# A change to a kernel

A Trainium2 kernel in Tile. Each change is traced through the code before it is run; then its result is given, and at the end why.

## The inputs

From the reference program:

~~~python
D_MODEL = 1024
BATCH = 1
SEQ = 256
DEPTH = 2
DN_HEADS = 8
DN_DK = 64
DN_DV = 64
DN_CHUNK = 64
CONV_W = 4
DN_QKV = DN_HEADS * (2 * DN_DK + DN_DV)
NSA_HEADS = 8
NSA_GROUPS = 2
NSA_HPG = NSA_HEADS // NSA_GROUPS
NSA_DH = 64
CMP_LEN = 32
CMP_STRIDE = 16
SEL_LEN = 64
SEL_TOP = 16
WINDOW = 512
NSA_Q_BLOCK = 64
ROPE_THETA = 10000.0
FFN_DIM = 3584
N_EXPERTS = 8
TOP_K = 2
EPS = 1e-6
NEG = -1e30
FORCE = 1e6
SPLIT_SIZES = (
    DN_QKV,
    DN_HEADS * DN_DV,
    DN_HEADS,
    DN_HEADS,
    NSA_HEADS * NSA_DH,
    NSA_GROUPS * NSA_DH,
    NSA_GROUPS * NSA_DH,
    NSA_GROUPS * NSA_DH,
    NSA_GROUPS * NSA_DH,
    NSA_GROUPS * NSA_DH,
    NSA_GROUPS * NSA_DH,
    3 * NSA_HEADS,
    2 * D_MODEL,
)
P_IN = sum(SPLIT_SIZES)
kernel_name = 'hybrid_deltanet_nsa_moe_adaln_trunk'
~~~

The reference program's inputs, by name, type and shape:

~~~text
x: float32 [1, 256, 1024]
c: float32 [1, 1024]
positions: int32 [1, 256]
w_ada: float32 [2, 1024, 6144]
b_ada: float32 [2, 6144]
norm_mix: float32 [2, 1024]
norm_ffn: float32 [2, 1024]
w_in: float32 [2, 1024, 5416]
conv_w: float32 [2, 4, 1536]
a_log: float32 [2, 8]
dt_bias: float32 [2, 8]
dn_norm: float32 [2, 64]
cmp_pos: float32 [2, 2, 32, 64]
w_cmp1: float32 [2, 2, 2048, 64]
w_cmp2: float32 [2, 2, 64, 64]
q_norm: float32 [2, 64]
k_norm: float32 [2, 3, 64]
w_oa: float32 [2, 512, 1024]
w_ob: float32 [2, 512, 1024]
w_out: float32 [2, 1024, 1024]
w1_dense: float32 [1, 1024, 3584]
w3_dense: float32 [1, 1024, 3584]
w2_dense: float32 [1, 3584, 1024]
w_router: float32 [1, 1024, 8]
w1_moe: float32 [1, 8, 1024, 3584]
w3_moe: float32 [1, 8, 1024, 3584]
w2_moe: float32 [1, 8, 3584, 1024]
~~~

## The kernel

This version passes the check below. Parts that the changes do not touch are left out, as marked.

~~~python
import math
from contextlib import ExitStack
import numpy as np
import concourse.bass as bass
import concourse.tile as tile
from concourse import mybir
F32 = mybir.dt.float32
F32R = mybir.dt.float32r
I32 = mybir.dt.int32
AF = mybir.ActivationFunctionType
OP = mybir.AluOpType
AX = mybir.AxisListType
P = 128
D = 1024
KT = 8
RAWS = 4
SPL = 3
SPLM = 1
RAWM = 2
QTAG = (("pj", "dn", "ns"), ("dn", "ns", "pj"))
NPE = (4, 4, 0, 2)
S = 256
NT = 2
PIN = 5416
FF = 3584
NE = 8
EPS = 1e-6
NEG = -1e30
MAGIC = 1597463007.0
BIGR = 12582912.0
O_Z, O_B, O_MG = 1536, 2048, 3368
NSA_W = O_MG - O_B
C_B, C_A, C_Q, C_CK, C_CV, C_SK, C_SV, C_WK, C_WV, C_NG = 0, 8, 16, 528, 656, 784, 912, 1040, 1168, 1296
# ... lines 34 to 40 left out
    ex = (np.arange(0, 64, 2, dtype=np.float32) / np.float32(64)).astype(np.float32)
# ... lines 42 to 73 left out
_, COFF = const_table()
NCONST = sum(n for _, n in COFF.values())
def trunk(ctx, tc, A, out, dbg=None, stop=None):
    nc = tc.nc
    dbg = dbg or (lambda name, ap: None)
    pool = lambda name, bufs=1, **k: ctx.enter_context(tc.tile_pool(name=name, bufs=bufs, **k))
    cst = pool("cst")
    raws = pool("raws")
    spl = pool("spl")
    act = pool("act")
    big = pool("big")
    BIG = ("L0", "L0b", "L1", "qk", "ge", "mg0")
    NSA = ("mt", "UU", "taba", "tabb", "tabca", "tabcb", "kT", "zb", "kd", "pr", "pT")
    cur = {}
    def bank(tag, name="ps"):
        if tag == "mi":
            seq["mi"] = seq.get("mi", -1) + 1
            tag = ("no", "pj", "pj")[seq["mi"] % 3]
        return cur["psum"].tile([P, 512], F32, tag=tag, name=name, bufs=cur["bufs"][tag])
    def psum_pool(name, **bufs):
        assert sum(bufs.values()) == 8
        es_ = ExitStack()
        cur["psum"] = es_.enter_context(tc.tile_pool(name=name, bufs=1, space=bass.MemoryType.PSUM))
        cur["bufs"] = bufs
        return es_
    mm = nc.tensor.matmul
    V, SC, G = nc.vector, nc.scalar, nc.gpsimd
    ct = cst.tile([P, NCONST], F32, name="ct")
    NC0 = 2 * P + 64
    nc.scalar.dma_start(ct[:, 0:NC0], A["consts"][:, 0:NC0])
    C = {k: ct[:, o:o + n] for k, (o, n) in COFF.items()}
    ident = C["ident"]
    ones = C["ones"]
    def tr(out_, in_, k=P):
        return nc.tensor.transpose(out_, in_, ident[:k, :k])
    def bc(ap, shape):
        return ap.to_broadcast(shape)
    def rsq(src, n, scale, name, post):
        ha = cst.tile([P, n], F32, tag=f"rsq_a{n}", name=name + "a", bufs=2)
        y = cst.tile([P, n], F32, tag=f"rsq_y{n}", name=name + "y", bufs=2)
        u = cst.tile([P, n], F32, tag=f"rsq_u{n}", name=name + "u", bufs=2)
# ... lines 115 to 117 left out
        V.tensor_scalar(u.bitcast(I32), ha.bitcast(I32), 1, None, op0=OP.logical_shift_right)
        V.tensor_scalar(y.bitcast(I32), u.bitcast(I32), -1.0, MAGIC - 2.0 ** 22, op0=OP.mult, op1=OP.add)
        V.tensor_tensor(u, y, y, op=OP.mult)
        V.scalar_tensor_tensor(u, u, -1.0, ha, op0=OP.mult, op1=OP.mult)
        V.scalar_tensor_tensor(u, u, 5.0 / 3, u, op0=OP.add, op1=OP.mult)
        V.scalar_tensor_tensor(y, u, 1.25, y, op0=OP.add, op1=OP.mult)
        V.tensor_tensor(u, y, y, op=OP.mult)
        V.scalar_tensor_tensor(u, u, -2.25, ha, op0=OP.mult, op1=OP.mult)
        V.scalar_tensor_tensor(y, u, 1.5, y, op0=OP.add, op1=OP.mult)
# ... lines 127 to 130 left out
    ini = es0.enter_context(tc.tile_pool(name="init", bufs=1))
    r1 = ini.tile([P, P], F32, name="r1")
    r2 = ini.tile([P, P], F32, name="r2")
    r3 = ini.tile([P, P], F32, name="r3")
    rc = ini.tile([8, P], F32, name="rc")
    xtok = ini.tile([P, NT, D], F32, name="xtok")
# ... lines 137 to 143 left out
    posi = cst.tile([P, 3], I32, name="posi")
    vb = cst.tile([P, 2, 272], F32, name="vb")
# ... lines 146 to 149 left out
    cols = cst.tile([P, 3, P], F32, name="cols")
    pt = bank("dn", "pcol")
    cact = cst.tile([P, 8], F32, name="cact")
    tr(pt[:, 0:8], rc, 8)
    SC.activation(cact, pt[:, 0:8], AF.Exp, scale=-1.0)
    V.tensor_scalar(cact, cact, 1.0, None, op0=OP.add)
# ... lines 156 to 163 left out
    xT = cst.tile([P, KT, S], F32, name="xT")
    acc = act.tile([P, NT, D], F32, tag="acc", name="acc")
    wr = cst.tile([P, KT, NE], F32, name="wr")
    def slot_raw(name):
        more = cur.get("raw") or []
        i = seq["load"] = seq.get("load", -1) + 1
        i %= RAWS + len(more)
        if i < RAWS:
            return raws.tile([P, 2048], F32, tag="raw", name=name, bufs=RAWS)
        pl_, tag = more[i - RAWS]
        return pl_.tile([P, 2048], F32, tag=tag, name=name, bufs=1)
    def load(src, k, n, name, per=0):
        per = per or min(k, 2048 // n // 4 * 4)
        rs = []
        for k0 in range(0, k, per):
            r = slot_raw(name)
            m = min(per, k - k0)
            r = r[:, :m * n].rearrange("p (k n) -> p k n", k=m)
            nc.sync.dma_start(r, src[:, k0:k0 + m])
            rs.append(r)
        return lambda k_, n_=None: rs[k_ // per][:, k_ % per] if n_ is None else rs[k_ // per][:, k_ % per:k_ % per + n_]
    seq = {"split": 0}
    def split(src, shape, name):
# ... lines 187 to 193 left out
        hi = pl_.tile([P, 1072], F32R, tag="hi" + tag, name=name + "h", bufs=n)
        lo = pl_.tile([P, 1072], F32R, tag="lo" + tag, name=name + "l", bufs=n)
        n = int(np.prod(shape))
        hi, lo = hi[:, :n], lo[:, :n]
# ... lines 198 to 202 left out
        cur["last"] = eng.tensor_tensor(lo, src, hi.bitcast(F32), op=OP.subtract).ins
        return hi, lo
    def mm3(o, w, x, start, stop):
        mm(o, w[0], x[0], start=start, stop=False, skip_group_check=True)
        mm(o, w[0], x[1], start=False, stop=False, skip_group_check=True)
        mm(o, w[1], x[0], start=False, stop=stop, skip_group_check=True)
    modc = [cst.tile([P, 48], F32, name=f"modc{l}") for l in range(2)]
    pend = []
    def ada(l, o, tag="pj", npe=0, turn=False):
        w = load(A["w_ada"][l][:, o:o + 512].rearrange("(k p) n -> p k n", p=P), KT, 512, f"ada{l}_{o}")
        acc = cur["tmp"].tile([P, 512], F32, tag="adacc", name=f"adacc{l}_{o}", bufs=2)
# ... lines 214 to 223 left out
    def flush():
        if not pend:
            return
        l, o, acc, tag, pa, turn = pend.pop()
# ... lines 228 to 231 left out
        if turn:
            red = cst.tile([P, 16], F32, tag="red", name="red", bufs=2)
            for i in range(2):
                tt = cur["tmp"].tile([P, S], F32, tag="ht", name="adat", bufs=3)
# ... lines 236 to 244 left out
    def norm_start(name, tag="dn", gather=False):
        pss = bank(tag, "pss")
        kept = []
        def add(k):
            sq = cur["tmp"].tile([P, S], F32, tag="ht", name=name + "s", bufs=3)
# ... lines 250 to 261 left out
        add.sums = pss
        return add
    def norm_scale(sums, name):
        return rsq(sums[:, 0:NT], 2, 1.0 / D, name + "r", None)
    def norm_bc(r, tag="dn"):
        pb = bank(tag, "pb")
        for t in range(NT):
            tr(pb[:, t * P:(t + 1) * P], bc(r[:, t:t + 1], [P, P]))
        return pb
    def norm_mod(l, which, name, pb, part=None):
        sh, sc_ = (0, 8) if which == 0 else (24, 32)
        w = (n_mix if which == 0 else n_ffn)[:, l * 8:l * 8 + 8]
        if not part:
            cur["am"] = cst.tile([P, 8], F32, tag="am", name=name + "am", bufs=2)
            cur["hx"] = (act.tile([P, KT, S], F32R, tag="hh", name=name + "h"),
                         act.tile([P, KT, S], F32R, tag="hl", name=name + "l"))
# ... lines 278 to 282 left out
        last = None
        for k in (*ks, None):
            if k is not None:
                s_ = modc[l][:, sh + k:sh + k + 1]
                f = cur["tmp"].tile([P, S], F32, tag="ht", name=name + "f", bufs=3)
# ... lines 288 to 293 left out
        return hh, hl
    def chunk_b(raw, x, c0=0, kk=KT, tag="pj", pb=None, ks=None):
        pb = bank(tag, "pj") if pb is None else pb
        for k4 in ks or range(0, kk, 4):
            hi, lo = split(raw(k4, 4)[:, :, c0:c0 + 256], (4, 256), "w")
            for k in range(4):
                for j in range(2):
                    c = slice(j * P, (j + 1) * P)
                    mm3(pb[:, j * S:(j + 1) * S], (hi[:, k, c], lo[:, k, c]), (x[0][:, k4 + k], x[1][:, k4 + k]),
                        start=(k4 + k == 0 and j == 0), stop=k4 + k == kk - 1)
        return pb
    def chunk_t(pb, raw, x, n, ks):
        for k4 in ks:
            hi, lo = split(raw(k4, 4), (4, n), "wn")
            for k in range(4):
                kt = k4 + k
                for t in range(NT):
                    s = slice(t * P, (t + 1) * P)
                    o = pb[t][:, 0:n]
                    mm(o, x[0][:, kt, s], hi[:, k], start=kt == 0, stop=False)
                    mm(o, x[0][:, kt, s], lo[:, k], start=False, stop=False)
                    mm(o, x[1][:, kt, s], hi[:, k], start=False, stop=kt == KT - 1)
    def win_cols(l, c0, n, k0=0):
        f = load(A["w_in"][l][k0 * P:, c0:c0 + n].rearrange("(k p) n -> p k n", p=P), KT - k0, n, f"win{l}_{c0}")
        return lambda k_, n_=None: f(k_ - k0, n_)
    def win_half(l, c0, n):
        return load(A["w_in"][l][0:D // 2, c0:c0 + n].rearrange("(k p) n -> p k n", p=P), 4, n, f"win{l}_{c0}")
    cs = cst.tile([P, 2, 3, 32], F32, name="cs")
    csf = cs.rearrange("p a t n -> p (a t n)")
    lg = csf[:, 0:24].rearrange("p (t e) -> p t e", e=8)
    before = csf[:, 24:88].rearrange("p (e o) -> p e o", e=8)
    gfr = (ct[:, COFF["los"][0]:COFF["los"][0] + 512], vb.rearrange("p l n -> p (l n)")[:, 0:512])
    def tables():
        posf = cst.tile([P, 3], F32, name="posf")
        G.tensor_copy(posf, posi)
        at = cur["tmp"].tile([P, 288], F32, tag="ang", name="ang")
# ... lines 330 to 333 left out
        G.tensor_scalar(tq, tq, BIGR, None, op0=OP.add)
# ... lines 335 to 349 left out
        G.tensor_tensor(ang, ang, tq, op=OP.subtract)
        G.tensor_scalar(cs[:, 0], ang, pi_lo, -pi_lo, op0=OP.min, op1=OP.max)
        SC.activation(cs, cs, AF.Sin)
    def rope_tabs(l, mp):
        ta = mp.tile([P, NT, 3, 64], F32, tag="taba", name=f"taba{l}")
        tb = mp.tile([P, NT, 3, 64], F32, tag="tabb", name=f"tabb{l}")
        tca = mp.tile([P, 64], F32, tag="tabca", name=f"tabca{l}")
        tcb = mp.tile([P, 64], F32, tag="tabcb", name=f"tabcb{l}")
        def mk(a, b, w, t):
            for h in range(2):
                G.tensor_tensor(a[:, h * 32:h * 32 + 32], w[:, h * 32:h * 32 + 32], cs[:, 0, t], op=OP.mult)
                G.tensor_tensor(b[:, h * 32:h * 32 + 32], w[:, 32 - h * 32:64 - h * 32], cs[:, 1, t], op=OP.mult)
            G.tensor_scalar(b[:, 0:32], b[:, 0:32], -1.0, None, op0=OP.mult)
# ... lines 363 to 367 left out
    def mixer(l, hx, mp, late, begun=()):
        rd = lambda c0, n: win_cols(l, c0, n)
        es_ = ExitStack()
        mq = es_.enter_context(tc.tile_pool(name="nsa", bufs=1, side="right"))
        T = lambda shape, name, bufs=1, tag=None: (
            big if (tag or name) in BIG else mq if (tag or name) in NSA else mp).tile(
# ... lines 374 to 379 left out
        npk = T([P, NT, 536], "npk")
        def proj(dst, c0, n):
            o0 = O_B + c0 + {id(npb): 0, id(npc): C_CK, id(npk): C_SK}[id(dst)]
            half = o0 in begun
            pb = begun[o0] if half else [bank("pj", "pn") for _ in range(NT)]
            with tc.issue_after(cur["normed"]) if half else ExitStack():
                chunk_t(pb, win_cols(l, o0, n, 4 if half else 0), hx, n, (4,) if half else (0, 4))
            for t in range(NT):
                if dst is npc:
                    for d in range(2):
                        SC.activation(dst[:, t, :, d], pb[t][:, 0:n].rearrange("p (a d) -> p a d", a=4), AF.Copy)
                else:
                    SC.activation(dst[:, t, c0:c0 + n], pb[t][:, 0:n], AF.Copy)
        K_SV, K_WK, K_WV, K_NG = C_SV - C_SK, C_WK - C_SK, C_WV - C_SK, C_NG - C_SK
        proj(npb, 0, 264)
        sg = T([P, NT, 32], "sg")
        def sigm(d, src):
            SC.activation(d, src, AF.Exp, scale=-1.0)
            V.tensor_scalar(d, d, 1.0, None, op0=OP.add)
            V.reciprocal(d, d)
# ... lines 400 to 407 left out
        V.tensor_scalar(ym, ya, 0.0, None, op0=OP.max)
        V.scalar_tensor_tensor(ye, ya, -1.0, ya, op0=OP.mult, op1=OP.min)
        SC.activation(ye, ye, AF.Exp)
        V.tensor_scalar(ya, ye, 2.0, None, op0=OP.add)
        V.reciprocal(ya, ya)
        V.tensor_tensor(ye, ye, ya, op=OP.mult)
        V.tensor_tensor(ya, ye, ye, op=OP.mult)
# ... lines 415 to 417 left out
        V.scalar_tensor_tensor(gg, gg, 1.0, ye, op0=OP.add, op1=OP.mult)
        V.scalar_tensor_tensor(gg, gg, 2.0, ym, op0=OP.mult, op1=OP.add)
# ... lines 420 to 467 left out
        for a8 in range(2):
            w1s = []
            for kv in range(2):
                w1 = cur["tmp"].tile([P, 512], F32, tag="adacc", name=f"wc1{l}{kv}{a8}", bufs=2)
# ... lines 472 to 557 left out
        for s, src in ((1, kf), (0, qf)):
            for b in range(4):
                sq = cur["tmp"].tile([P, S], F32, tag="ht", name="sq", bufs=3)
# ... lines 561 to 577 left out
        X = bv
        kb = T([P, 4, S], "kb")
        masks = mq.tile([P, 2, P], F32R, tag="masks", name=f"masks{l}")
# ... lines 581 to 593 left out
        UU = T([P, 3, 16, 16], "UU")
        U, Lc, ub = UU[:, 0], UU[:, 1], UU[:, 2]
        L32 = eb[:, 1024:1536].rearrange("p (n i) -> p n i", n=16)
        ev, od = C["half"][:, 0:1], C["half"][:, 1:2]
        LT = lambda t, hs_: L0[hs_.start // 4][:, :, 0, 0:P] if t == 0 else L1[:, hs_, 0]
# ... lines 599 to 664 left out
        py = bank("dn", "py")
# ... lines 666 to 671 left out
        V.tensor_tensor(T32, T32, v16(p2), op=OP.subtract)
# ... lines 673 to 678 left out
        py = bank("dn", "py")
# ... lines 680 to 690 left out
        W = T([P, 8, 64], "W", tag="cx")
# ... lines 692 to 712 left out
        of = T([P, 4, S], "of", tag="kb")
# ... lines 714 to 724 left out
        for b in range(4):
            sq = cur["tmp"].tile([P, S], F32, tag="ht", name="sq", bufs=3)
# ... lines 727 to 731 left out
        V.tensor_tensor(rr, rq, rq, op=OP.mult)
        V.tensor_tensor(rr, rr, pq[:, 0:16].rearrange("p (t h) -> p t h", t=NT), op=OP.mult)
        ro = rsq(rr.rearrange("p t h -> p (t h)"), 16, 1.0 / 64, f"ro{l}", 0.5).rearrange("p (t h) -> p t h", t=NT)
        V.tensor_tensor(rr, rq, ro, op=OP.mult)
# ... lines 736 to 775 left out
        mx = T([P, NT, 8, 2], "mx")
# ... lines 777 to 827 left out
        bh = mp.tile([P, 4, S], F32R, tag="qT", name=f"obh{l}")
        bl = mp.tile([P, 4, S], F32R, tag="npk", name=f"obl{l}")
        SC.activation(bh, ob, AF.Copy)
        V.tensor_tensor(bl, ob, bh.bitcast(F32), op=OP.subtract)
        es_.close()
        if l:
            early.append(es1.enter_context(tc.tile_pool(name="early", bufs=1, side="right")))
        def gates(half):
            m_ = T([P, KT, S], f"mg{half}", tag="ge" if half else None)
            for c in range(2):
                raw = rd(O_MG + half * D + c * 512, 512)
                for b in range(0, 4, 2):
                    SC.activation(m_[:, c * 4 + b:c * 4 + b + 2], v2(chunk_b(raw, hx, b * P)), AF.Tanh, scale=0.5)
                late(half * 3 + c)
            return m_
        def outproj(w, x, m_, half):
            for c in range(2):
                cw = slice(c * 512, (c + 1) * 512)
# ... lines 846 to 858 left out
        raw = rd(O_Z, 512)
        xhl = big.tile([P, 2, 4, S], F32R, tag="qk", name=f"oa{l}")
# ... lines 861 to 873 left out
        yh = act.tile([P, KT, S], F32R, tag="hh", name=f"yh{l}")
        yl = act.tile([P, KT, S], F32R, tag="hl", name=f"yl{l}")
# ... lines 876 to 880 left out
        if l:
# ... lines 882 to 888 left out
            am = cst.tile([P, 8], F32, tag="am", name="am", bufs=2)
            wam = T([P, KT, NE], "wam", tag="sg")
            V.scalar_tensor_tensor(am, modc[1][:, 32:40], 1.0, n_ffn[:, 8:16], op0=OP.add, op1=OP.mult)
            V.tensor_tensor(wam, wr, bc(am[:, :, None], [P, KT, NE]), op=OP.mult)
            pb8 = bank("ns", "pb8")
            for k in range(KT):
# ... lines 895 to 899 left out
            V.tensor_copy(lg[:, NT], pb8[:, 0:8])
        add = norm_start(f"n{l}", gather=True)
        for c in range(2):
            cw = slice(c * 512, (c + 1) * 512)
            raw = load(A["w_out"][l][:, cw].rearrange("(k p) n -> p k n", p=P), KT, 512, f"wout{l}{c}")
            for j in range(4):
                if j % 2 == 0:
                    po = chunk_b(raw, (yh, yl), j * P)
                k = c * 4 + j
                V.scalar_tensor_tensor(xT[:, k], po[:, (j % 2) * S:(j % 2) * S + S], modc[l][:, 16 + k:17 + k],
                                       xT[:, k], op0=OP.mult, op1=OP.add)
                if l == 0 or k < KT - 2:
# ... lines 912 to 915 left out
        def part(k):
            mm(pl[0:8, 0:S], wam[:, k], xT[:, k], start=k == 0, stop=k == KT - 1, skip_group_check=True)
        with tc.manual_schedule(engines={mybir.EngineType.PE}):
            for k in range(5):
                part(k)
# ... lines 921 to 928 left out
            for q in range(2):
                for t in range(NT):
                    pt_ = bank(("dn", "ns")[q], "pxt")
                    for j in range(4):
                        tr(pt_[:, j * P:(j + 1) * P], xT[:, q * 4 + j, t * P:(t + 1) * P])
                    px.append((q, t, pt_))
                if q == 0:
                    for t in range(NT):
                        tr(pl[:, t * 8:t * 8 + 8], lt[:, t * P:(t + 1) * P], 8)
        return add, pl, px, am
    def dense(hx, mp):
        py = [bank(t, "py") for t in ("dn", "dn", "dn", "no")]
        v2 = lambda ps_: ps_.rearrange("p (j s) -> p j s", j=2)
        more = [(0, 5120), (0, 5632)] + [(1, 512 * i) for i in range(12)]
        def up(c):
            cw = slice(c * 256, (c + 1) * 256)
            r1_ = load(A["w1_dense"][0][:, cw].rearrange("(k p) n -> p k n", p=P), KT, 256, f"w1_{c}")
            r3_ = load(A["w3_dense"][0][:, cw].rearrange("(k p) n -> p k n", p=P), KT, 256, f"w3_{c}")
            return [chunk_b(r_, hx) for r_ in (r1_, r3_)]
        def mid(pb):
            u = mp.tile([P, 2, S], F32, tag="mt", name="u", bufs=2)
            uh = mp.tile([P, 2, S], F32R, tag="pr", name="uh", bufs=2)
            ul = mp.tile([P, 2, S], F32R, tag="pT", name="ul", bufs=2)
            SC.activation(u, v2(pb[0]), AF.Silu)
            V.tensor_tensor(u, u, v2(pb[1]), op=OP.mult)
            SC.activation(uh, u, AF.Copy)
            V.tensor_tensor(ul, u, uh.bitcast(F32), op=OP.subtract)
            return uh, ul
        def down(c, uh, ul):
            r2_ = load(A["w2_dense"][0][c * 256:c * 256 + 256].rearrange("(j p) n -> p j n", p=P), 2, D, f"w2_{c}", 2)
            for j in range(2):
                hi, lo = split(r2_(j), (D,), "w2")
                for k in range(KT):
                    kc = slice(k * P, k * P + P)
                    mm3(py[k // 2][:, (k % 2) * S:(k % 2) * S + S], (hi[:, kc], lo[:, kc]), (uh[:, j], ul[:, j]),
                        start=(c == 0 and j == 0 and k % 2 == 0), stop=(c == 13 and j == 1))
        last = None
        for c in range(14):
            pb = up(c)
            if last:
                down(*last)
            last = (c, *mid(pb))
            with tc.issue_after(cur["normed"]):
                ada(*more[c], tag="ns", turn=True)
        down(*last)
        flush()
        add = norm_start("n2", "ns")
        for k in range(KT):
            V.scalar_tensor_tensor(xT[:, k], py[k // 2][:, (k % 2) * S:(k % 2) * S + S], modc[0][:, 40 + k:41 + k],
                                   xT[:, k], op0=OP.mult, op1=OP.add)
            add(k)
        return add
    def moe(mp, lg, rf, px, am, manual):
        T = lambda shape, name, dt=F32, bufs=1, tag=None: mp.tile(shape, dt, tag=tag or name, name=name, bufs=bufs)
        v4 = lambda ps_: ps_.rearrange("p (n i) -> p n i", n=4)
        W1, W3, W2 = (A[n][0] for n in ("w1_moe", "w3_moe", "w2_moe"))
        rank = T([P, NT, 8], "rank")
        sel = T([P, NT, 8], "sel")
        cmp_ = T([P, NT, 8, 8], "cmp", bufs=2, tag="u")
        eq = T([P, NT, 8, 8], "eq", bufs=2, tag="u")
        own, other = bc(lg[:, :, :, None], [P, NT, 8, 8]), bc(lg[:, :, None, :], [P, NT, 8, 8])
        V.tensor_tensor(eq, own, other, op=OP.is_equal)
        V.tensor_tensor(cmp_, own, other, op=OP.is_lt)
        V.tensor_tensor(eq, eq, bc(before[:, None], [P, NT, 8, 8]), op=OP.mult)
        V.tensor_tensor(cmp_, cmp_, eq, op=OP.add)
        V.tensor_reduce(rank, cmp_, axis=AX.X, op=OP.add)
        V.tensor_scalar(sel, rank, 2.0, None, op0=OP.is_lt)
        def one_hot(slot_e, small=False):
            oneh = T([P, NT, P], "oneh")
            for t in range(NT):
                if small:
                    V.tensor_scalar(oneh[:, t].rearrange("p (a i) -> p a i", a=2), bc(C["iota1"][:, None, 0:64], [P, 2, 64]),
                                    slot_e[:, t:t + 1], None, op0=OP.is_equal)
                else:
                    V.tensor_scalar(oneh[:, t], C["iota1"], slot_e[:, t:t + 1], None, op0=OP.is_equal)
            return oneh
        xr = act.tile([P, NT, D], F32, tag="hh", name="xr")
        for q, t, pt_ in px:
            cur["xr"] = SC.activation(xr[:, t, q * 512:q * 512 + 512], pt_, AF.Copy, scale=rf[:, t:t + 1]).ins
        for q, t, pt_ in px:
            SC.activation(acc[:, t, q * 512:q * 512 + 512], pt_, AF.Copy)
        mi = lambda name: bank("pj", name)
        def hidden():
            seq["ph"] = seq.get("ph", -1) + 1
            return bank(("dn", "dn", "dn", "no")[seq["ph"] % 4], "ph")
        pk = mi("pk")
        mm(pk[:, 0:8], C["upi"], sel[:, 0], start=True, stop=True)
        mm(pk[:, 8:16], ones, sel[:, 0], start=True, stop=False)
        mm(pk[:, 8:16], C["upi"], sel[:, 1], start=False, stop=True)
        mm(pk[:, 16:24], ones, sel[:, 0], start=True, stop=False)
        mm(pk[:, 16:24], ones, sel[:, 1], start=False, stop=True)
        cnt0 = T([P, 1], "cnt0", I32)
        V.tensor_copy(cnt0, pk[:, 16:17])
        slot = T([P, NT, 8], "slot")
        V.tensor_tensor(slot, sel, pk[:, 0:16].rearrange("p (t e) -> p t e", t=NT), op=OP.mult)
        def gathered(oneh, q, f):
            pg = mi("pg")
            for j in range(4):
                k = q * 4 + j
                for t in range(NT):
                    mm(pg[:, j * P:(j + 1) * P], xr[:, t, k * P:(k + 1) * P], oneh[:, t], start=t == 0, stop=t == NT - 1)
            for j in range(4):
                k = q * 4 + j
                V.tensor_scalar(f[j], pg[:, j * P:(j + 1) * P], am[:, k:k + 1], modc[1][:, 24 + k:25 + k],
                                op0=OP.mult, op1=OP.add)
        def gather(oneh, done=None):
            gh = T([P, KT, P], "gh", F32R)
            gl = T([P, KT, P], "gl", F32R)
            for q, (k0, n) in enumerate(((0, 4), (4, 4)) if done is None else ((0, 5), (5, 3))):
                ks = slice(k0, k0 + n)
                if done is None:
                    f = T([P, 4, P], "gf", F32, 2, tag="u")
                    gathered(oneh, q, [f[:, j] for j in range(4)])
                else:
                    f = done[q]
                SC.activation(gh[:, ks], f, AF.Copy)
                V.tensor_tensor(gl[:, ks], f, gh[:, ks].bitcast(F32), op=OP.subtract)
            return gh, gl
        def gather_small(oneh):
            g = T([P, KT, 64], "gs", tag="gh")
            pg = mi("pg")
            for k in range(KT):
                for t in range(NT):
                    mm(pg[:, k * 64:(k + 1) * 64], xr[:, t, k * P:(k + 1) * P], oneh[:, t, 0:64], start=t == 0, stop=t == NT - 1)
            for k in range(KT):
                V.tensor_scalar(g[:, k], pg[:, k * 64:(k + 1) * 64], am[:, k:k + 1], modc[1][:, 24 + k:25 + k],
                                op0=OP.mult, op1=OP.add)
            return [g[:, k] for k in range(KT)]
        def turned(oneh, dt=F32R):
            onet = T([P, S], "onet", dt, 2)
            pt_ = mi("pot")
            for t in range(NT):
                tr(pt_[:, t * P:(t + 1) * P], oneh[:, t])
            SC.activation(onet, pt_[:, 0:S], AF.Copy)
            return onet
        GRP = ((0, 1024), (1024, 1024), (2048, 1024), (3072, 512))
        def blocks(w, e, r0, n, c0, width, get):
            per = 2048 // width
            for i in range(0, n, per):
                r = loaded.pop(0) if loaded else fetch(w, e, r0 + i * P, per, c0, width, get)
                for j in range(per):
                    yield r[:, j]
        def fetch(w, e, a, per, c0, width, get):
            r = get().rearrange("p (k n) -> p k n", k=per)
            nc.sync.dma_start(r, w[bass.ds(e, 1), a:a + per * P, c0:c0 + width].rearrange("e (k p) n -> p (e k) n", p=P))
            return r
        class Large:
            def __init__(self, e, g, get):
                self.e, self.g, self.get, self.u, self.py = e, g, get, {}, None
            def up(self, q):
                c0, width = GRP[q]
                gh, gl = self.g
                self.ph = []
                for w in (W1, W3):
                    pa = [hidden() for _ in range(width // 512)]
                    for k, raw in enumerate(blocks(w, self.e, 0, KT, c0, width, self.get)):
                        cur["lo"] = V
                        hi, lo = split(raw, (width,), "wm")
                        for s_, d_ in ((gh, hi), (gl, hi), (gh, lo)):
                            for i, p_ in enumerate(pa):
                                mm(p_, s_[:, k], d_[:, i * 512:i * 512 + 512], start=k == 0 and d_ is hi and s_ is gh,
                                   stop=k == KT - 1 and d_ is lo)
                    self.ph.append(pa)
            def mid(self, q):
                if q == 0:
                    self.uu = T([P, 2, 8, P], "uu", F32R)
                uh, ul = self.u[q] = self.uu[:, 0], self.uu[:, 1]
                for i, (p1, p3) in enumerate(zip(*self.ph)):
                    u = T([P, 512], "u", F32, 2)
                    SC.activation(u, p1, AF.Silu)
                    V.tensor_tensor(u, u, p3, op=OP.mult)
                    pt_ = mi("put")
                    for j in range(4):
                        tr(pt_[:, j * P:(j + 1) * P], u[:, j * P:(j + 1) * P])
                    b = slice(4 * i, 4 * i + 4)
                    SC.activation(uh[:, b], v4(pt_), AF.Copy)
                    V.tensor_tensor(ul[:, b], v4(pt_), uh[:, b].bitcast(F32), op=OP.subtract)
            def down(self, q):
                c0, width = GRP[q]
                if q == 0:
                    self.py = [bank("ns", "py") for _ in range(2)]
                uh, ul = self.u[q]
                nb = width // P
                for j, raw in enumerate(blocks(W2, self.e, c0, nb, 0, D, self.get)):
                    cur["lo"] = V
                    hi, lo = split(raw, (D,), "w2")
                    for s_, d_ in ((uh, hi), (ul, hi), (uh, lo)):
                        for n, p_ in enumerate(self.py):
                            mm(p_, s_[:, j], d_[:, n * 512:n * 512 + 512], start=q + j == 0 and d_ is hi and s_ is uh,
                               stop=q == 3 and j == nb - 1 and d_ is lo)
            def scatter(self, n, onet, fin):
                y = T([P, 512], "u", F32, 2)
                V.tensor_tensor(y, self.py[n], gfr[n], op=OP.mult)
                yh, yl = T([P, 512], "yh", F32R), T([P, 512], "yl", F32R)
                SC.activation(yh, y, AF.Copy)
                V.tensor_tensor(yl, y, yh.bitcast(F32), op=OP.subtract)
                po = [mi("pso") for t in range(NT)]
                for i, y_ in enumerate((yh, yl)):
                    for t in range(NT):
                        mm(po[t], onet[:, t * P:(t + 1) * P], y_, start=i == 0, stop=i == 1)
                for t in range(NT):
                    fin(t, n, po[t])
        class Small:
            def __init__(self, e, g, get):
                self.e, self.g, self.get, self.u, self.py = e, g, get, {}, None
            def up(self, q):
                c0, width = GRP[q]
                h = width // 2
                self.ph = []
                for w in (W1, W3):
                    p_ = hidden()
                    for k, raw in enumerate(blocks(w, self.e, 0, KT, c0, width, self.get)):
                        for i in range(2):
                            mm(p_[i * 64:i * 64 + 64, 0:h], self.g[k], raw[:, i * h:i * h + h], start=k == 0, stop=k == KT - 1,
                               skip_group_check=True)
                    self.ph.append(p_)
            def mid(self, q):
                h = GRP[q][1] // 2
                nb = h // P
                u = T([P, 512], "u", F32, 2)
                p1, p3 = self.ph
                SC.activation(u[:, 0:h], p1[:, 0:h], AF.Silu)
                V.tensor_tensor(u[:, 0:h], u[:, 0:h], p3[:, 0:h], op=OP.mult)
                pt_ = mi("put")
                for j in range(nb):
                    tr(pt_[:, j * P:(j + 1) * P], u[:, j * P:(j + 1) * P])
                if q == 0:
                    self.uu = T([P, 2, 4, P], "us", tag="uu")
                ut = self.u[q] = self.uu[:, q % 2]
                SC.activation(ut[:, 0:nb], pt_[:, 0:h].rearrange("p (n i) -> p n i", n=nb), AF.Copy)
            def down(self, q):
                c0, width = GRP[q]
                if q == 0:
                    self.py = bank("ns", "py")
                nb = width // P
                for j, raw in enumerate(blocks(W2, self.e, c0, nb, 0, D, self.get)):
                    i, b = divmod(j, nb // 2)
                    for n in range(2):
                        mm(self.py[n * 64:n * 64 + 64], self.u[q][:, b, i * 64:i * 64 + 64], raw[:, n * 512:n * 512 + 512],
                           start=q + j == 0, stop=q == 3 and j == nb - 1, skip_group_check=True)
            def scatter(self, t, onet, fin):
                if t == 0:
                    self.y = T([P, 512], "yh")
                    V.tensor_tensor(self.y, self.py, gf2, op=OP.mult)
                po = [mi("pso") for n in range(2)]
                for n in range(2):
                    r = slice(n * 64, n * 64 + 64)
                    mm(po[n], onet[r, t * P:(t + 1) * P], self.y[r], start=True, stop=True)
                for n in range(2):
                    fin(t, n, po[n])
        gf2 = T([P, 512], "gf2")
        seq["m"] = 0
        cur["spl"] = mp
        ring = ([(big, t, 1) for t in BIG] + [(raws, "raw", RAWS)] * RAWS + [(act, "hl", 1)] + [(early[0], "rawm", RAWM)] * RAWM
                + [(None, xT.rearrange("p k s -> p (k s)"), 1)])
        ring = [tag if pl_ is None else pl_.tile([P, 2048], F32, tag=tag, name=f"m{i}", bufs=n)
                for i, (pl_, tag, n) in enumerate(ring)]
        def tiles():
            i = seq["m"]
            seq["m"] += 1
            return ring[i % len(ring)]
        def add_to(w, done=None):
            def fin(t, n, po):
                d = slice(n * 512, n * 512 + 512)
                V.scalar_tensor_tensor(acc[:, t, d], po, w(t), acc[:, t, d], op0=OP.mult, op1=OP.add)
                if done:
                    done(t, d)
            return fin
        o_ = out.rearrange("o (t p) d -> p (o t) d", p=P)
        def store(t, d):
            (nc.sync if t else nc.scalar).dma_start(o_[:, t, d], acc[:, t, d])
        SMALL = 4
        cnti = T([P, 1], "cnti", I32)
        ordi = T([P, 7], "ordi", I32)
        comb = T([P, NT, 8], "comb")
        late_ = T([P, NT, 8], "late")
        sp = T([P, NT, 7], "sp")
        cp = T([P, NT, 7], "cp")
        cnt = T([P, 8], "cnt")
        oneh = one_hot(slot[:, :, 0])
        g0 = (T([P, 5, P], "g0"), cols)
        g0k = [g0[0][:, k] for k in range(5)] + [g0[1][:, k] for k in range(3)]
        gathered(oneh, 0, g0k[0:4])
        gathered(oneh, 1, g0k[4:8])
        V.tensor_copy(cnt, pk[:, 16:24])
        manual.close()
        loaded = []
        for q in range(2):
            c0, width = GRP[q]
            for w in (W1, W3):
                for i in range(0, KT, 2):
                    if len(loaded) < len(ring):
                        loaded.append(fetch(w, 0, i * P, 2, c0, width, tiles))
        def rest(PLACE):
            r8 = T([P, 8], "r8")
            more, same_ = T([P, 8, 8], "more"), T([P, 8, 8], "same")
            own_, other_ = bc(cnt[:, :, None], [P, 8, 8]), bc(cnt[:, None, :], [P, 8, 8])
            V.tensor_tensor(more, own_, other_, op=OP.is_lt)
            V.tensor_tensor(same_, own_, other_, op=OP.is_equal)
            V.tensor_tensor(same_, same_, before, op=OP.mult)
            V.tensor_tensor(more, more, same_, op=OP.add)
            V.tensor_reduce(r8, more[:, :, 1:8], axis=AX.X, op=OP.add)
            perm = T([P, 7, 7], "perm")
            pe_ = T([P, 7, 7], "pe", tag="same")
# ... lines 1233 to 1235 left out
            V.tensor_tensor(pe_, perm, bc(C["iota8"][:, None, 1:8], [P, 7, 7]), op=OP.mult)
            V.tensor_reduce(of_, pe_, axis=AX.X, op=OP.add)
            V.tensor_copy(ordi, of_)
            def sorted_(dst, src):
                for t in range(NT):
                    V.tensor_tensor(pe_, perm, bc(src[:, t, None, 1:8], [P, 7, 7]), op=OP.mult)
                    V.tensor_reduce(dst[:, t], pe_, axis=AX.X, op=OP.add)
            sorted_(sp, slot)
            few = T([P, 8], "few")
            V.tensor_scalar(few, r8, float(SMALL), 64.0, op0=OP.is_ge, op1=OP.mult)
            V.memset(few[:, 0:1], 0.0)
            for t in range(NT):
                V.scalar_tensor_tensor(late_[:, t], slot[:, t], -128.0, few, op0=OP.add, op1=OP.add)
            V.tensor_tensor(cnt, cnt, few, op=OP.add)
            mx_ = T([P, 1], "mx")
            V.tensor_reduce(mx_, cnt, axis=AX.X, op=OP.max)
            V.tensor_copy(cnti, mx_)
            oh = [T([P, NT, 8], f"oh{i}") for i in range(2)]
            m = [T([P, NT], f"m{i}") for i in range(2)]
            wt = T([P, 2, NT], "wt")
            for i in range(2):
                V.tensor_scalar(oh[i], rank, float(i), None, op0=OP.is_equal)
                V.tensor_tensor(comb, lg, oh[i], op=OP.mult)
                V.tensor_reduce(m[i], comb, axis=AX.X, op=OP.add)
            V.tensor_tensor(wt[:, 1], m[1], m[0], op=OP.subtract)
            SC.activation(wt[:, 1], wt[:, 1], AF.Exp)
            V.tensor_scalar(wt[:, 0], wt[:, 1], 1.0, None, op0=OP.add)
            V.reciprocal(wt[:, 0], wt[:, 0])
            V.tensor_tensor(wt[:, 1], wt[:, 1], wt[:, 0], op=OP.mult)
            for i in range(2):
                V.tensor_tensor(oh[i], oh[i], bc(wt[:, i][:, :, None], [P, NT, 8]), op=OP.mult)
            V.tensor_tensor(comb, oh[0], oh[1], op=OP.add)
            dbg("comb", comb)
            sorted_(cp, comb)
            for n in range(2):
                r = slice(n * 64, n * 64 + 64)
                SC.activation(gf2[r], gfr[n][r], AF.Copy)
        weight = lambda i: (lambda t: cp[:, t, i - 1:i] if i else comb[:, t, 0:1])
        def experts(first, PLACE):
            kinds = [first] + [place >= SMALL for place in PLACE]
            oneh = one_hot(slot[:, :, 0], first)
            g = [a[:, 0:64] for a in g0k] if first else gather(oneh, g0)
            prev = None
            for i, small in enumerate(kinds):
                if i == 0:
                    ex = (Small if small else Large)(0, g, tiles)
                else:
                    e = nc.values_load(ordi[0:1, i - 1:i], engines=[mybir.EngineType.SP], min_val=1, max_val=7,
                                       skip_runtime_bounds_check_because="it is the number of one of the experts 1 to 7")
                    ex = (Small if small else Large)(e, g, tiles)
                for q in range(4):
                    ex.up(q)
                    if i + q == 0:
                        onet = turned(oneh, F32 if first else F32R)
                        rest(PLACE)
                    if q == 0:
                        ex.mid(0)
                    if q < 2 and prev:
                        prev.scatter(q, lonet, add_to(weight(i - 1)))
                    if q == 0:
                        continue
                    if q == 3 and i < NE - 1:
                        oneh = one_hot(sp[:, :, i], kinds[i + 1])
                    ex.down(q - 1)
                    ex.mid(q)
                    if q == 3 and i < NE - 1:
                        g = (gather_small if kinds[i + 1] else gather)(oneh)
                        lonet, onet = onet, turned(oneh, F32 if kinds[i + 1] else F32R)
                ex.down(3)
                prev = ex
            for n in range(2):
                prev.scatter(n, onet, add_to(weight(NE - 1), store))
        was, had = dict(seq), list(loaded)
        few0 = nc.values_load(cnt0[0:1, 0:1], min_val=0, max_val=S)
        with tc.If(few0 > 64) as branch:
            experts(False, (4, 0, 1, 5, 2, 3, 6))
        with branch.Else():
            seq.update(was)
            loaded[:] = had
            experts(True, (0, 4, 1, 2, 5, 3, 6))
        mx = nc.values_load(cnti[0:1, 0:1], min_val=0, max_val=S + 64)
        with tc.If(mx > P):
            with tc.For_i(0, NE, 1) as ev:
                es_ = T([P, NT], "es")
                ec = T([P, NT], "ec")
                V.tensor_copy(es_, late_[:, :, bass.ds(ev, 1)].rearrange("p t o -> p (t o)"))
                V.tensor_copy(ec, comb[:, :, bass.ds(ev, 1)].rearrange("p t o -> p (t o)"))
                oneh = one_hot(es_)
                g = gather(oneh)
                onet = turned(oneh)
                ex = Large(ev, g, lambda: raws.tile([P, 2048], F32, tag="raw", name="ro", bufs=RAWS))
                for q in range(4):
                    ex.up(q)
                    ex.mid(q)
                    ex.down(q)
                for n in range(2):
                    ex.scatter(n, onet, add_to(lambda t: ec[:, t:t + 1]))
            for n in range(2):
                for t in range(NT):
                    store(t, slice(n * 512, n * 512 + 512))
    cur["tmp"] = ini
    cur["raw"] = [(ini, f"more{i}") for i in range(4)]
    def small(part):
        dma = nc.sync.dma_start
        if part == 0:
            ps_ = A["positions"]
            dma(posi[:, 0:2], ps_.rearrange("o (t p) -> p (o t)", p=P))
            dma(posi[0:30, 2:3], bass.AP(tensor=ps_.tensor, offset=ps_.offset + 31, ap=[[0, 2], [16, 15], [1, 1]]))
            dma(r2[0:96], A["conv_w"].rearrange("l w (a p) -> (l w a) p", p=P))
            dn = A["dn_norm"]
            dma(r2[96:98].rearrange("l (h d) -> l h d", h=2),
                bass.AP(tensor=dn.tensor, offset=dn.offset, ap=[[64, 2], [0, 2], [1, 64]]))
        else:
            dma(r3[0:64], A["cmp_pos"].rearrange("l k (a b) d -> (l k a) (b d)", b=2))
        for name, o, n in ((("a_log", 0, 8), ("dt_bias", 8, 8)), (("q_norm", 16, 64), ("k_norm", 80, 192)))[part]:
            src = A[name]
            dma(vb[:, :, o:o + n], bass.AP(tensor=src.tensor, offset=src.offset, ap=[[0, P], [n, 2], [1, n]]))
        if part:
            dma(wr, A["w_router"][0].rearrange("(k p) e -> p k e", p=P))
    def columns(j, r, tag="dn"):
        pt = bank(tag, "pcol")
        tr(pt[:, 0:P], r)
        SC.activation(cols[:, j], pt[:, 0:P], AF.Copy)
# ... lines 1359 to 1365 left out
    ss = cst.tile([P, NT], F32, name="ss")
    for t in range(NT):
        SC.activation(cur["tmp"].tile([P, D], F32, tag="sqx", name="sqx"), xtok[:, t], AF.Square, accum_out=ss[:, t:t + 1])
# ... lines 1369 to 1374 left out
    pbs = ini.tile([P, S], F32, name="pbs")
# ... lines 1376 to 1381 left out
    hx = norm_mod(0, 0, "hm0", pbs, part=0)
    cur["lo"] = G
    begun[O_B] = [bank("ns", "pn") for _ in range(NT)]
    chunk_t(begun[O_B], raw_b, hx, 264, (0,))
# ... lines 1386 to 1391 left out
    tables()
    nc.sync.dma_start(ct[:, NC0:], A["consts"][:, NC0:])
    flush()
    cur["lo"] = None
    norm_mod(0, 0, "hm0", pbs, part=1)
    columns(1, r2, "no")
# ... lines 1398 to 1403 left out
    with tc.tile_pool(name="mix", bufs=1) as mp:
        cur["tmp"] = mp
        for l in range(2):
            if l:
                hx = norm_mod(l, 0, f"hm{l}", norm_bc(norm_scale(add.sums, f"hm{l}")))
            def late(i):
                if l == 0:
                    for j in ((0, 1), (2,), (), (3,), (4, 5), ())[i]:
                        ada(0, 2048 + 512 * j)
            add = mixer(l, hx, mp, late, () if l else begun)
            if l:
                add, pl, px, am = add
# ... lines 1416 to 1419 left out
            if l == 0:
                hx = norm_mod(l, 1, f"hf{l}", norm_bc(norm_scale(add.sums, f"hf{l}")))
                cur["raw"] = [(big, t) for t in BIG]
                with tc.tile_pool(name="dense", bufs=1) as mq:
# ... lines 1424 to 1432 left out
    with tc.tile_pool(name="moe", bufs=1) as mp:
        cur["tmp"] = mp
        moe(mp, lg[:, 0:NT], rf, px, am, manual)
    es1.close()
    ps1.close()
_INS = ["x", "c", "positions", "w_ada", "b_ada", "norm_mix", "norm_ffn", "w_in", "conv_w", "a_log", "dt_bias", "dn_norm",
        "cmp_pos", "w_cmp1", "w_cmp2", "q_norm", "k_norm", "w_oa", "w_ob", "w_out", "w1_dense", "w3_dense", "w2_dense",
        "w_router", "w1_moe", "w3_moe", "w2_moe"]
def kernel(**inputs):
    import concourse.bacc as _bacc
    from concourse.bass_utils import run_bass_kernel_spmd as _run
    nc = _bacc.Bacc("TRN2", target_bir_lowering=False, num_devices=1)
    arrays, args = {}, {}
    for name in _INS + ["consts"]:
        a = const_table()[0] if name == "consts" else np.ascontiguousarray(inputs[name])
        arrays[f"in_{name}_dram"] = a
        args[name] = nc.dram_tensor(f"in_{name}_dram", a.shape, mybir.dt.from_np(a.dtype), kind="ExternalInput").ap()
    out = nc.dram_tensor("out_0_dram", (1, S, D), F32, kind="ExternalOutput").ap()
    with tile.TileContext(nc, schedule_with_timeline_sim=True) as tc, ExitStack() as ctx:
        trunk(ctx, tc, args, out)
    r = _run(nc, [arrays], core_ids=[0])
    return r.results[0]["out_0_dram"]
~~~

## The check

Each version is built for the chip and then run in the instruction-level simulator with its race detector on. The run must end, and the outputs must be finite and agree with the reference within bounds. A version can fail by a data race, a semaphore race, a deadlock, NaN or inf, wrong values, a read of memory that it has not written, or a refusal by the build. The simulator fills memory that was never written with NaN and refuses most reads of bytes that still belong to an earlier tile. Tile gives a tile its slot at its first write; tiles of one tag take their slots in the order in which the code first writes them, while other ready work may be reordered; a deadlock over slots is found when the kernel is built.

## Change 1, to the kernel above

~~~diff
--- before.py
+++ after.py
@@ -986,6 +986,9 @@
         sel = T([P, NT, 8], "sel")
         cmp_ = T([P, NT, 8, 8], "cmp", bufs=2, tag="u")
         eq = T([P, NT, 8, 8], "eq", bufs=2, tag="u")
+        most = T([P, 8], "most")
+        G.memset(most, 128.0)
+        G.memset(most[:, 0:1], 64.0)
         own, other = bc(lg[:, :, :, None], [P, NT, 8, 8]), bc(lg[:, :, None, :], [P, NT, 8, 8])
         V.tensor_tensor(eq, own, other, op=OP.is_equal)
         V.tensor_tensor(cmp_, own, other, op=OP.is_lt)
@@ -1017,8 +1020,6 @@
         mm(pk[:, 8:16], C["upi"], sel[:, 1], start=False, stop=True)
         mm(pk[:, 16:24], ones, sel[:, 0], start=True, stop=False)
         mm(pk[:, 16:24], ones, sel[:, 1], start=False, stop=True)
-        cnt0 = T([P, 1], "cnt0", I32)
-        V.tensor_copy(cnt0, pk[:, 16:17])
         slot = T([P, NT, 8], "slot")
         V.tensor_tensor(slot, sel, pk[:, 0:16].rearrange("p (t e) -> p t e", t=NT), op=OP.mult)
         def gathered(oneh, q, f):
@@ -1063,15 +1064,16 @@
             return onet
         GRP = ((0, 1024), (1024, 1024), (2048, 1024), (3072, 512))
         def blocks(w, e, r0, n, c0, width, get):
-            per = 2048 // width
-            for i in range(0, n, per):
-                r = loaded.pop(0) if loaded else fetch(w, e, r0 + i * P, per, c0, width, get)
-                for j in range(per):
+            i = 0
+            while i < n:
+                m, r = loaded.pop(0) if loaded else fetch(w, e, r0 + i * P, 2048 // width, c0, width, get)
+                for j in range(m):
                     yield r[:, j]
+                i += m
         def fetch(w, e, a, per, c0, width, get):
             r = get().rearrange("p (k n) -> p k n", k=per)
             nc.sync.dma_start(r, w[bass.ds(e, 1), a:a + per * P, c0:c0 + width].rearrange("e (k p) n -> p (e k) n", p=P))
-            return r
+            return per, r
         class Large:
             def __init__(self, e, g, get):
                 self.e, self.g, self.get, self.u, self.py = e, g, get, {}, None
@@ -1166,11 +1168,11 @@
                     for n in range(2):
                         mm(self.py[n * 64:n * 64 + 64], self.u[q][:, b, i * 64:i * 64 + 64], raw[:, n * 512:n * 512 + 512],
                            start=q + j == 0, stop=q == 3 and j == nb - 1, skip_group_check=True)
-            def scatter(self, t, onet, fin):
+            def scatter(self, t, onet, fin, last=False):
                 if t == 0:
                     self.y = T([P, 512], "yh")
                     V.tensor_tensor(self.y, self.py, gf2, op=OP.mult)
-                po = [mi("pso") for n in range(2)]
+                po = [hidden() if last else mi("pso") for n in range(2)]
                 for n in range(2):
                     r = slice(n * 64, n * 64 + 64)
                     mm(po[n], onet[r, t * P:(t + 1) * P], self.y[r], start=True, stop=True)
@@ -1196,7 +1198,7 @@
             return fin
         o_ = out.rearrange("o (t p) d -> p (o t) d", p=P)
         def store(t, d):
-            (nc.sync if t else nc.scalar).dma_start(o_[:, t, d], acc[:, t, d])
+            (nc.sync if t == d.start // 512 else nc.scalar).dma_start(o_[:, t, d], acc[:, t, d])
         SMALL = 4
         cnti = T([P, 1], "cnti", I32)
         ordi = T([P, 7], "ordi", I32)
@@ -1204,13 +1206,21 @@
         late_ = T([P, NT, 8], "late")
         sp = T([P, NT, 7], "sp")
         cp = T([P, NT, 7], "cp")
+        oneh = one_hot(slot[:, :, 0])
         cnt = T([P, 8], "cnt")
-        oneh = one_hot(slot[:, :, 0])
+        over = [T([P, 8], f"over{i}") for i in range(2)]
+        need = T([P, 1], "need")
+        needi = T([P, 1], "needi", I32)
+        V.tensor_copy(cnt, pk[:, 16:24])
+        V.tensor_tensor(over[0], cnt, most, op=OP.is_gt)
+        V.tensor_scalar(over[1], cnt, 64.0, None, op0=OP.is_gt)
+        V.scalar_tensor_tensor(over[0], over[0], 8.0, over[1], op0=OP.mult, op1=OP.add)
+        V.tensor_reduce(need, over[0], axis=AX.X, op=OP.add)
+        V.tensor_copy(needi, need)
         g0 = (T([P, 5, P], "g0"), cols)
         g0k = [g0[0][:, k] for k in range(5)] + [g0[1][:, k] for k in range(3)]
         gathered(oneh, 0, g0k[0:4])
         gathered(oneh, 1, g0k[4:8])
-        V.tensor_copy(cnt, pk[:, 16:24])
         manual.close()
         loaded = []
         for q in range(2):
@@ -1273,6 +1283,12 @@
         weight = lambda i: (lambda t: cp[:, t, i - 1:i] if i else comb[:, t, 0:1])
         def experts(first, PLACE):
             kinds = [first] + [place >= SMALL for place in PLACE]
+            if first:
+                more = [(spl, t, SPL) for t in ("hi", "lo") * SPL] + [(mp, t, SPLM) for t in ("hi2", "lo2") * SPLM]
+                blk = [(w, i * P, GRP[1]) for w in (W1, W3) for i in range(KT)][2 * (len(loaded) - KT):]
+                blk += [(W2, i * P, (0, D)) for i in range(KT)]
+                for (pl_, tag, n), (w, a, (c0, width)) in zip(more, blk):
+                    loaded.append(fetch(w, 0, a, 1, c0, width, lambda: pl_.tile([P, 1072], F32, tag=tag, name="half", bufs=n)[:, 0:1024]))
             oneh = one_hot(slot[:, :, 0], first)
             g = [a[:, 0:64] for a in g0k] if first else gather(oneh, g0)
             prev = None
@@ -1304,35 +1320,37 @@
                 ex.down(3)
                 prev = ex
             for n in range(2):
-                prev.scatter(n, onet, add_to(weight(NE - 1), store))
+                prev.scatter(n, onet, add_to(weight(NE - 1), store), last=n == 1)
+        def left_over():
+            mx = nc.values_load(cnti[0:1, 0:1], min_val=0, max_val=S + 64)
+            with tc.If(mx > P):
+                with tc.For_i(0, NE, 1) as ev:
+                    es_ = T([P, NT], "es")
+                    ec = T([P, NT], "ec")
+                    V.tensor_copy(es_, late_[:, :, bass.ds(ev, 1)].rearrange("p t o -> p (t o)"))
+                    V.tensor_copy(ec, comb[:, :, bass.ds(ev, 1)].rearrange("p t o -> p (t o)"))
+                    oneh = one_hot(es_)
+                    g = gather(oneh)
+                    onet = turned(oneh)
+                    ex = Large(ev, g, lambda: raws.tile([P, 2048], F32, tag="raw", name="ro", bufs=RAWS))
+                    for q in range(4):
+                        ex.up(q)
+                        ex.mid(q)
+                        ex.down(q)
+                    for n in range(2):
+                        ex.scatter(n, onet, add_to(lambda t: ec[:, t:t + 1]))
+                for n in range(2):
+                    for t in range(NT):
+                        store(t, slice(n * 512, n * 512 + 512))
         was, had = dict(seq), list(loaded)
-        few0 = nc.values_load(cnt0[0:1, 0:1], min_val=0, max_val=S)
-        with tc.If(few0 > 64) as branch:
+        many = nc.values_load(needi[0:1, 0:1], min_val=0, max_val=72)
+        with tc.If(many > 4) as branch:
             experts(False, (4, 0, 1, 5, 2, 3, 6))
+            left_over()
         with branch.Else():
             seq.update(was)
             loaded[:] = had
             experts(True, (0, 4, 1, 2, 5, 3, 6))
-        mx = nc.values_load(cnti[0:1, 0:1], min_val=0, max_val=S + 64)
-        with tc.If(mx > P):
-            with tc.For_i(0, NE, 1) as ev:
-                es_ = T([P, NT], "es")
-                ec = T([P, NT], "ec")
-                V.tensor_copy(es_, late_[:, :, bass.ds(ev, 1)].rearrange("p t o -> p (t o)"))
-                V.tensor_copy(ec, comb[:, :, bass.ds(ev, 1)].rearrange("p t o -> p (t o)"))
-                oneh = one_hot(es_)
-                g = gather(oneh)
-                onet = turned(oneh)
-                ex = Large(ev, g, lambda: raws.tile([P, 2048], F32, tag="raw", name="ro", bufs=RAWS))
-                for q in range(4):
-                    ex.up(q)
-                    ex.mid(q)
-                    ex.down(q)
-                for n in range(2):
-                    ex.scatter(n, onet, add_to(lambda t: ec[:, t:t + 1]))
-            for n in range(2):
-                for t in range(NT):
-                    store(t, slice(n * 512, n * 512 + 512))
     cur["tmp"] = ini
     cur["raw"] = [(ini, f"more{i}") for i in range(4)]
     def small(part):
~~~

### Trace

1. The diff, hunk by hunk.
- New `most` [P,8] in the moe pool, with two GpSimd memsets.
- `cnt0` and its copy from `pk` are removed.
- `blocks` and `fetch` carry a row count per loaded tile.
- `Small.scatter` gains `last`, taking its PSUM from `hidden()` (tags dn, no) instead of pj.
- `store` chooses its queue by `t == d.start // 512`.
- New tiles `over0`, `over1`, `need`, `needi`; the copy of `cnt` moves ahead of the two `gathered` calls.
- `experts(True, ...)` preloads into tags hi, lo of `spl` and hi2, lo2 of `mp`.
- The left-over loop becomes `left_over()`, called inside the If branch; the condition becomes `many > 4`.

2. Are `most` and `need` written before they are read, and legal? `G.memset(most, 128.0)` covers all 8 columns, then column 0 becomes 64. Both are SBUF writes, so the GpSimd bar on PSUM is not touched. `cnt` is copied from `pk[:, 16:24]`, which the two matmuls with `ones` wrote on all partitions. `over[0]`, `over[1]`, `need` and `needi` then follow one another on VectorE, with Tile supplying the waits. Largest value: 8 experts × (8 + 1) = 72, equal to `max_val=72`. Removing `cnt0` leaves no reader, since its `values_load` goes too.

3. Does the new condition pick the right branch? An expert over its limit adds 8 and one over 64 adds 1, so `many <= 4` means expert 0 has at most 64 tokens, none of the others more than 128, and at most four more than 64. In the Else branch `(0, 4, 1, 2, 5, 3, 6)` gives Large to places 0, 1, 2, 3 and Small to 4, 5, 6. The ranking in `rest` sorts by count, so the four fullest are Large. No tokens remain over, and leaving `left_over` out there is sound.

4. Do the half blocks match their consumers? The ring has 6 + 4 + 1 + 2 + 1 = 14 entries. The prefetch offers 16 blocks and takes 14: q=0 takes 8, q=1 takes W1's 4 and W3's i = 0 and 2. The slice starts at 2·(14 − 8) = 12, leaving W3 rows i = 4 to 7. Eight slots are zipped: hi and lo three times each, hi2, lo2. They take W3 i=4..7 and W2 i=0..3.

In `up(1)` W3 pops two tiles with m=2 (i reaches 4), then four with m=1 (i reaches 8). `down(0)` pops four with m=1, then fetches per=2 at i=4 and i=6. Each tile gives [:, 0:1024] as (1, 1024), matching `width`. The lambda is called inside `fetch` at once, so its loop variables are current.

5. Could those half tiles starve `split`? Expert 0 in this branch is Small, whose `up` and `down` feed `raw` straight to the matmul. The next expert is `PLACE[0] = 0`, Large, and its first `split` is written after `down(0)` of expert 0 has read all eight halves. Their slots are freed by work ahead of the new writers. The lines of `split` that choose pool and tag are partly left out; `SPL`, `SPLM` and `cur["spl"] = mp` are consistent with the list.

6. Is `last` passed to a class that lacks it? `Large.scatter` takes only n, onet, fin. Both PLACE tuples end in 6, and 6 >= SMALL, so the last `prev` is Small. `hidden()` hands out dn, dn, dn, no; by then the last `mid(3)` has read its hidden banks. The final scatter's two banks are separate tiles. `store` keeps one queue for each (t, d) block, and Tile tracks the repeated stores to `out`.

7. Moving `left_over` deserves a slot trace. Its loader is `lambda: raws.tile([P, 2048], F32, tag="raw", name="ro", bufs=RAWS)` with `RAWS = 4`. Who holds those four slots? `ring` contains `[(raws, "raw", RAWS)] * RAWS`: four tiles, m6 to m9, created once before the branches and written by the prefetch `loaded.append(fetch(w, 0, i * P, 2, c0, width, tiles))`. They are not remade for each use: `return ring[i % len(ring)]` hands back the same tiles.

8. When are m6 to m9 last accessed? In the old order, both branches came first and the left-over If came after them, so every accessor of the ring preceded "ro". In the new order the code is: If { experts(False), left_over }, Else { `loaded[:] = had`, experts(True) }. The Else branch reads m6 to m9 through `had` (entries 6 to 9 of the 14, W3 of q=0 and W1 of q=1) and later rewrites them through `tiles()`. So accessors of all four raw tiles stand after `left_over` in the traced order.

9. Does a different slot serve the first "ro" write? In `left_over`, `ex.up(0)` calls `blocks`; `loaded` is empty by then, since `experts(False)` popped all 14, so `fetch` calls the lambda and its DMA is the first write of a "raw" tile. All four slots belong to ring tiles. A release depends on all accessors of its tile, and those include the Else branch's. The Else follows the If, and an If is scheduled as one unit that cannot be interleaved with outside instructions. So the write inside the If waits for a slot whose release waits for instructions that come only after that If.

10. Is there an escape, that the two branches exclude each other at run time? The tiles were made outside both branches, and nothing printed renews them per branch or restores their slots. The other tags in `left_over` (es, ec, oneh, gh, gl, u, onet, uu, yh, yl) are made anew inside each branch, with no earlier holder read in the Else; `late_`, `comb` and `acc` are not replaced. Only "raw" is caught.

11. Weighing: branch arithmetic, half blocks, PSUM banks and the new counts all close. The slot cycle on "raw" does not depend on data or schedule and would be met while building, even if the inputs never enter the If. The remaining doubt is how Tile accounts for releases across If and Else. The forecast is a deadlock over slots at build.

Verdict before the run: it deadlocks (chance of passing: 24 in 100).

### Result

The version deadlocked.

~~~text
DeadlockException: Deadlock detected!
Tile ro_16455 (needed by I-16394, BassTileConditionalBlock from kernel.py::1326) is waiting for a slot of tag 'raw' of pool 'raws' (bufs=4); all of that tag's slots are held by m6_9945, m7_9946, m8_9947, m9_9948.
If the tiles on a line above must be live at the same time, raise bufs= for their tag or give some of them another tag.
  line 1469, in kernel: with tile.TileContext(nc, schedule_with_timeline_sim=True) as tc, ExitStack() as ctx:
~~~

## Trying a fix

Steps 8 and 9 found it: `ro_16455` is the left-over loader's first tile, and `m6_9945` to `m9_9948` are the ring's four `raw` tiles (`bufs=4`), still wanted by the Else. The loader should take its tiles from the ring, which the If already rewrites.

~~~diff
--- before.py
+++ after.py
@@ -1333,5 +1333,5 @@
                     g = gather(oneh)
                     onet = turned(oneh)
-                    ex = Large(ev, g, lambda: raws.tile([P, 2048], F32, tag="raw", name="ro", bufs=RAWS))
+                    ex = Large(ev, g, tiles)
                     for q in range(4):
                         ex.up(q)
~~~

No new `raw` tile is asked for, so m6 to m9 may live through the Else. One loop pass takes 28 tiles in `up` and 14 in `down`: 42, three turns of the 14-entry ring, with no added space. `seq.update(was)` restores the ring position for the Else. The risk is older tiles written inside the nested loop, or a second fault in the half blocks, whose `split` tags are partly unseen; both look smaller than the fault removed. Chance of passing: 80 in 100.

The patched version passed the check.

The pass confirms that the build finds slots once the left-over loop takes ring tiles; nothing was run on a chip. The patch cures the fault and keeps the change's branch layout. It gives up the loop's own `raw` tiles for fixed turns of the ring. No output shows whether the inputs entered that loop, so its results there are not proven. `left_over()` could instead stand behind the Else, at the cost of its place in the If.

## Why change 1 failed

A tile written before a branch keeps its slot until its last accessor in the order of the code and, where that stands in the If or in the Else, until the whole branch ends. The message and the code's order fit the rule. That the sides exclude each other at run time frees no slot. Before the change, `with tc.If(mx > P):` stood behind the Else, so the ring was finished before the loop asked for tiles.

On a chip. The build stops while the instructions are being ordered, so no program exists and nothing reaches a chip.

The trace in hindsight. Steps 7 to 9 decided it, and they hold.

Step 10 is false where it lists "es, ec" among tags "made anew inside each branch": both are made only in the left-over loop. Its list also omits the tiles that `split` makes there and the PSUM banks that `bank` hands out. The cause stands regardless.

The counts hold on recounting: 14 ring entries, slice start 12, eight half tiles, a maximum of 72.

Step 5 rested partly on left-out lines of `split`. The patched version keeps the half tiles, the `need` test, `last` and the new `store` order, and it passed. The build therefore found no slot deadlock in them, and no second fault showed. Since the output names no branch taken, the values of each branch are not shown separately.

To carry over. When a block that takes new tiles of a tag is moved into one side of a branch, list who holds that tag's slots and check which holders were written before the branch and are used in either side of it, or are still read or written by later code, in the Else or behind the branch. The block needs at least one slot that none of those holders keeps.
